# A change to a kernel

A Trainium2 kernel in raw Bass. Each change is traced through the code before it is run; then its result is given, and at the end why.

## The inputs

From the reference program:

~~~python
D_MODEL = 2048
BATCH = 1
SEQ = 512
DEPTH = 1
CHUNK = 64
MIX_WIDTH = D_MODEL
HG_HEADS = 8
HG_HEAD_DIM = 128
HG_WIDTH = HG_HEADS * HG_HEAD_DIM
ATT_HEADS = 8
ATT_HEAD_DIM = 128
ATT_WIDTH = ATT_HEADS * ATT_HEAD_DIM
LEFT_CHUNKS = 8
BAND = (LEFT_CHUNKS + 1) * CHUNK
REL_CLIP = 128
D_FF = 5632
CONV_WIDTH = 3
PLE_DIM = 256
EPS = 1e-6
IN_SPLITS = (HG_WIDTH, HG_WIDTH, HG_WIDTH, HG_WIDTH, ATT_WIDTH, ATT_WIDTH, ATT_WIDTH)
IN_COLS = sum(IN_SPLITS)
kernel_name = "hybrid_hgrn2_chunkattn_convffn_ple"
_drawn_inputs = setup_inputs
def setup_inputs(seed: int = 0) -> dict:
    key = jax.random.key(seed)
    ks = jax.random.split(key, 20)
    f32 = jnp.float32
    nrm = lambda k, shape, s: jax.random.normal(k, shape, f32) * s
    return {
        "x": nrm(ks[0], (BATCH, SEQ, D_MODEL), 1.0),
        "p": nrm(ks[1], (DEPTH, BATCH, SEQ, PLE_DIM), 1.0),
        "norm_mix": 1.0 + nrm(ks[2], (DEPTH, D_MODEL), 0.02),
        "w_in": nrm(ks[3], (DEPTH, D_MODEL, IN_COLS), D_MODEL ** -0.5),
        "lb_logits": nrm(ks[4], (DEPTH + 1, HG_WIDTH), 0.5),
        "hg_norm": 1.0 + nrm(ks[5], (DEPTH, HG_HEAD_DIM), 0.02),
        "rel_bias": nrm(ks[6], (DEPTH, ATT_HEADS, 2 * REL_CLIP + 1), 0.5),
        "w_out": nrm(ks[7], (DEPTH, MIX_WIDTH, D_MODEL), MIX_WIDTH ** -0.5),
        "norm_ffn": 1.0 + nrm(ks[8], (DEPTH, D_MODEL), 0.02),
        "w_up": nrm(ks[9], (DEPTH, D_MODEL, 2 * D_FF), D_MODEL ** -0.5),
        "conv_w": nrm(ks[10], (DEPTH, CONV_WIDTH, 2 * D_FF), CONV_WIDTH ** -0.5),
        "conv_b": nrm(ks[11], (DEPTH, 2 * D_FF), 0.02),
        "w_down": nrm(ks[12], (DEPTH, D_FF, D_MODEL), D_FF ** -0.5),
        "norm_ple": 1.0 + nrm(ks[13], (DEPTH, D_MODEL), 0.02),
        "w_ple_gate": nrm(ks[14], (DEPTH, D_MODEL, D_MODEL), D_MODEL ** -0.5),
        "w_ple_proj": nrm(ks[15], (DEPTH, PLE_DIM, D_MODEL), PLE_DIM ** -0.5),
        "final_norm": 1.0 + nrm(ks[16], (D_MODEL,), 0.02),
    }
def setup_inputs(seed=0):
    import zlib
    import numpy as np
    out = dict(_drawn_inputs(seed))
    spreads = {}
    factors = {'norm_mix': 4.549,
     'hg_norm': 5.919,
     'norm_ffn': 12.469,
     'conv_b': 12.382,
     'norm_ple': 200.0,
     'final_norm': 24.528,
     'p': 8.0,
     'w_ple_gate': 8.0,
     'w_ple_proj': 8.0}
    for name, (base, spread) in spreads.items():
        noise = np.random.default_rng([zlib.crc32(name.encode()), seed]).standard_normal(out[name].shape)
        drawn = base * np.exp(spread * noise) if base else spread * noise
        out[name] = __import__('jax').numpy.asarray(drawn.astype(out[name].dtype))
    for name, factor in factors.items():
        out[name] = (out[name] * factor).astype(out[name].dtype)
    return out
~~~

## The kernel

This version passes the check below. Parts that the changes do not touch are left out, as marked.

~~~python
from contextlib import ExitStack
import concourse.bass as bass
from concourse import mybir
F32 = mybir.dt.float32
F32R = mybir.dt.float32r
U32 = mybir.dt.uint32
ALU = mybir.AluOpType
ACT = mybir.ActivationFunctionType
AX = mybir.AxisListType
P = 128
S = 512
D = 2048
KT = D // P
HEADS = 8
NJ = 7
UK = 8
FFT = 5632 // P
GROUPS = 4
FG = FFT // GROUPS
PK = 2
CT = S // P
LEVELS = 8
EPS = 1e-6
LOWEST = -3.3895314e38
SU = 2 * NJ
EK = 7
GK = 9
U_OUT = HEADS * SU
U_REST = U_OUT + 8
U_FFN = U_REST + 2 * (KT - 3)
U_GRP = 4 * FG + KT
U_PLE = U_FFN + GROUPS * U_GRP
U_END = U_PLE + 2 * KT
def level_offset(m):
    return 1024 - 1024 // m
def build(nc, xT, gains, w_in, lb_logits, hg_gain, bias_rows, w_early, w_finish, w_out,
          w_up, conv, w_down, w_gate, pT, masks, eye, outT):
    with ExitStack() as ctx:
        def sb(name, shape, dt=F32):
            return ctx.enter_context(nc.sbuf_tensor(name, shape, dt))
        def sem(name):
            return ctx.enter_context(nc.semaphore(name))
# ... lines 43 to 52 left out
        ident = sb("ident", [P, P])
        lbl = sb("lbl", [P, 2, HEADS])
        lb = sb("lb", [P, 6, HEADS])
        lb_now = sb("lb_now", [P, 2])
        hgn = sb("hgn", [P, 1])
# ... lines 58 to 64 left out
        def at(name, off, shape, dt=F32):
            return nc.alloc_sbuf_tensor_at(name, shape, dt, offset=off)
# ... lines 67 to 107 left out
        prob = [at(f"prob{i}", o + 2048 * i, [P, S]) for i in range(2)]; o += 4096
        bias = at("bias", o, [P, HEADS, 2 * P]); o += 8192
        assert o <= RH + 32768
        pt = [ctx.enter_context(nc.psum_tensor(f"pt{i}", [P, S], F32)) for i in range(3)]
        pl = [ctx.enter_context(nc.psum_tensor(f"pl{i}", [P, S], F32)) for i in range(2)]
        px = ctx.enter_context(nc.psum_tensor("px", [P, S], F32))
        py = ctx.enter_context(nc.psum_tensor("py", [P, S], F32))
        ps = ctx.enter_context(nc.psum_tensor("ps", [P, S], F32))
# ... lines 116 to 121 left out
        gain_in = sem("gain_in")
        const_in = sem("const_in")
        bias_in = sem("bias_in")
        p_in = sem("p_in")
        consts = sem("consts")
# ... lines 127 to 133 left out
        h_final = sem("h_final")
        lb_step = sem("lb_step")
        lb_exp = sem("lb_exp")
        bias_cut = sem("bias_cut")
        hg_in = sem("hg_in")
        lb_set = sem("lb_set")
        hg_upd = sem("hg_upd")
        lvl_done = sem("lvl_done")
# ... lines 142 to 180 left out
        def wait(eng, s, value):
            if not (isinstance(value, int) and value <= 0):
                eng.wait_ge(s, value)
        def bank(hh, j):
            if isinstance(hh, int) and hh == 0 and j in (2, 3):
                return pl[j - 2]
            return pt[2 if j == 6 else j % 2]
        def odd_blocks(ap, m):
            return ap.rearrange("p (b two m) -> p b two m", two=2, m=m)[:, :, 1, :]
        def wait_apart(eng, s, value):
            if isinstance(value, int):
                wait(eng, s, value)
            else:
                ready = eng.snap(value)
                eng.wait_ge(consts, 1)
                eng.wait_ge(s, ready)
# ... lines 197 to 199 left out
            def load(slot, src, width, freed):
                wait(sp, lo_ready, freed)
                sp.dma_start(raw[slot][:, 0:width], src).then_inc(raw_in[slot], 16)
            def load_x(i):
                sp.dma_start(h[:, 2 * i:2 * i + 2, :], xT[:, 2 * i:2 * i + 2, :]).then_inc(x_in[i], 16)
            load_x(0)
            load(0, w_in[0], UK * P, 0)
            for i in range(1, 8):
                load_x(i)
            load(1, w_in[1], UK * P, 0)
            with sp.Fori(1, U_OUT // 2) as i:
                load(0, w_in[2 * i], UK * P, 2 * i - 1)
                load(1, w_in[2 * i + 1], UK * P, 2 * i)
            for e in range(6):
                load(e % 2, w_early[e], EK * P, U_OUT + e - 1)
            load(0, w_finish[:, 0:4 * P], 4 * P, U_OUT + 5)
            load(1, w_finish[:, 4 * P:6 * P], 2 * P, U_OUT + 6)
            sp.wait_ge(y_hg, HEADS)
            sp.wait_ge(y_att, HEADS)
            load_x(0)
            load_x(1)
            load(0, w_out[0], UK * P, U_REST - 1)
            load(1, w_out[1], UK * P, U_REST)
            for i in range(2, 5):
                load_x(i)
            load(0, w_out[2], UK * P, U_REST + 1)
            for i in range(5, 8):
                load_x(i)
            load(1, w_out[3], UK * P, U_REST + 2)
            with sp.Fori(2, KT - 3) as i:
                load(0, w_out[2 * i], UK * P, U_REST + 2 * i - 1)
                load(1, w_out[2 * i + 1], UK * P, U_REST + 2 * i)
            with sp.Fori(0, GROUPS) as g:
                with sp.Fori(0, 2 * FG) as i:
                    load(0, w_up[g * (4 * FG) + 2 * i], UK * P, U_FFN + U_GRP * g + 2 * i - 1)
                    load(1, w_up[g * (4 * FG) + 2 * i + 1], UK * P, U_FFN + U_GRP * g + 2 * i)
                with sp.Fori(0, KT // 2) as i:
                    load(0, w_down[g * KT + 2 * i], FG * P, U_FFN + U_GRP * g + 4 * FG + 2 * i - 1)
                    load(1, w_down[g * KT + 2 * i + 1], FG * P, U_FFN + U_GRP * g + 4 * FG + 2 * i)
            load(0, w_gate[0], GK * P, U_PLE - 1)
            load(1, w_gate[1], GK * P, U_PLE)
            sp.wait_ge(unit_done, U_PLE)
            sp.dma_start(p_raw[:], pT).then_inc(p_in, 16)
            with sp.Fori(1, KT) as i:
                load(0, w_gate[2 * i], GK * P, U_PLE + 2 * i - 1)
                load(1, w_gate[2 * i + 1], GK * P, U_PLE + 2 * i)
            for i in range(8):
                sp.wait_ge(res_ready, 2 * i + 2)
                sp.dma_start(outT[:, 2 * i:2 * i + 2, :], result[:, 2 * i:2 * i + 2, :]).then_inc(stored, 16)
            sp.wait_ge(stored, 8 * 16)
        @block.gpsimd
        def _(pool):
            nc.gpsimd.memset(ones[:], 1.0)
            nc.gpsimd.memset(eps[:], EPS).then_inc(consts, 1)
            for r in range(4):
                wait(pool, ms_done, r)
                nc.gpsimd.memset(sq_sum[:], 0.0).then_inc(sq_added, 1)
                with pool.Fori(0, KT // 2) as i:
                    for b in range(2):
                        n = r * (KT + 1) + 2 * i + b
                        pool.wait_ge(sq_ready, r * KT + 2 * i + b + 1)
                        pool.wait_ge(sq_added, n + 1)
                        nc.gpsimd.tensor_tensor(sq_sum[:], sq_sum[:], sq[b][:], ALU.add).then_inc(sq_added, 1)
        @block.scalar
        def _(act):
            def split(n, slot, width, count=None):
                act.wait_ge(raw_in[slot], 16 * count)
                wait(act, unit_done, n - 1)
                nc.scalar.activation(w_hi[slot][:, 0:width], raw[slot][:, 0:width], ACT.Copy).then_inc(hi_ready, 1)
            def norm_high(m, dst, g):
                nc.scalar.activation(dst[:, bass.ds(m, 1), :], h[:, bass.ds(m, 1), :], ACT.Copy,
                                     scale=gain[:, g, bass.ds(m, 1)]).then_inc(nh_ready, 1)
            def square(m, b):
                nc.scalar.activation(sq[b][:], h[:, bass.ds(m, 1), :], ACT.Square).then_inc(sq_ready, 1)
            def norm_root(r):
                act.wait_ge(ms_done, r + 1)
                nc.scalar.activation(root[:], px[:], ACT.Sqrt, bias=eps[:], scale=1.0 / D).then_inc(root_ready, 1)
            act.dma_start(gain[:], gains).then_inc(gain_in, 16)
            act.wait_ge(gain_in, 16)
            act.wait_ge(consts, 1)
            for m in range(KT):
                if m % 2 == 0:
                    act.wait_ge(x_in[m // 2], 16)
                norm_high(m, a_hi, 0)
                if m == 0:
                    split(0, 0, UK * P, 1)
            split(1, 1, UK * P, 1)
            act.dma_start(ident[:], eye).then_inc(const_in, 16)
            act.dma_start(lbl[:], lb_logits).then_inc(const_in, 16)
            act.dma_start(hgn[:], hg_gain).then_inc(const_in, 16)
            act.dma_start(mask[:], masks).then_inc(const_in, 16)
            act.dma_start(conv_c[:], conv).then_inc(const_in, 16)
            for m in range(KT):
                wait(act, sq_added, m if m > 1 else 0)
                square(m, m % 2)
                if m in (4, 12):
                    split(2 + m // 8, m // 8, UK * P, 2)
            act.wait_ge(nl_ready, KT)
            act.wait_ge(sq_ready, KT)
            act.wait_ge(lb_step, 1)
            nc.scalar.activation(lb[:, 1:3, :], lb[:, 1:3, :], ACT.Exp).then_inc(lb_exp, 1)
            act.dma_start(bias[:], bias_rows).then_inc(bias_in, 16)
            def mix(g, s):
                if s == 0:
                    act.wait_ge(evac_done, NJ * g + NJ)
                    nc.scalar.activation(fg[:, 0:S], stage[0][:], ACT.Sigmoid)
                    nc.scalar.activation(k[:], stage[0][:], ACT.Sigmoid, scale=-1.0)
                    nc.scalar.activation(q[:], stage[1][:], ACT.Silu)
                    nc.scalar.activation(gate[:], stage[3][:], ACT.Silu).then_inc(hg_in, 1)
                if s == 1:
                    act.wait_ge(vt_done, g + 1)
                    nc.scalar.activation(v_hg[:].rearrange("p c d -> p (c d)"), px[:], ACT.Copy).then_inc(v_copied, 1)
                    nc.scalar.activation(v_att[:].rearrange("p c d -> p (c d)"), py[:], ACT.Copy).then_inc(v_copied, 1)
                if 2 <= s <= 5:
                    t = s - 2
                    act.wait_ge(pt_done, CT * g + t + 1)
                    nc.scalar.activation(prob_t[:, 0:t + 1, t * P:(t + 1) * P],
                                         py[:, 0:(t + 1) * P].rearrange("p (j t) -> p j t", t=P),
                                         ACT.Copy).then_inc(pt_copied, 1)
                if 1 <= s <= 4:
                    t = s - 1
                    act.wait_ge(sc_max, CT * g + t + 1)
                    nc.scalar.activation(prob[t % 2][:, 0:(t + 1) * P], prob[t % 2][:, 0:(t + 1) * P], ACT.Exp,
                                         bias=neg_max[:, t % 2:t % 2 + 1],
                                         accum_out=row_sum[:, t % 2:t % 2 + 1]).then_inc(sc_exp, 1)
                if s == 6:
                    act.wait_ge(att_out, g + 1)
                    nc.scalar.activation(y[:, bass.ds(2 * g + 1, 1), :], py[:], ACT.Copy).then_inc(y_att, 1)
                if s == 9:
                    act.wait_ge(kt_done, g + 1)
                    nc.scalar.activation(k_tok[:].rearrange("p c d -> p (c d)"), px[:], ACT.Copy).then_inc(kt_copied, 1)
                if s == 11:
                    act.wait_ge(hg_og, g + 1)
                    nc.scalar.activation(o_sq[:], py[:], ACT.Square).then_inc(hg_sq, 1)
                if s == 12:
                    act.wait_ge(hg_ms, g + 1)
                    nc.scalar.activation(o_rs[:], px[:], ACT.Sqrt, bias=eps[:], scale=1.0 / P).then_inc(hg_root, 1)
            def y_split(kk):
                nc.scalar.activation(y_hi[:, kk, :], y[:, kk, :], ACT.Copy).then_inc(yh_ready, 1)
            def pair(hh, mixing):
                for s in range(SU):
                    if mixing or s >= 4:
                        split(SU * hh + s, s % 2, UK * P, NJ * hh + s // 2 + 1)
                    if s >= 1 and mixing:
                        mix(hh - 1, s - 1)
                    if not mixing and s == 7:
                        norm_root(0)
            pair(0, False)
            with act.Fori(1, HEADS) as hh:
                pair(hh, True)
            split(U_OUT, 0, EK * P, U_OUT // 2 + 1)
            for s in range(13):
                if s in (3, 5, 7, 9):
                    e = (s + 1) // 2
                    split(U_OUT + e, e % 2, EK * P, (U_OUT + e) // 2 + 1)
                if s == 11:
                    split(U_OUT + 6, 0, 4 * P, U_OUT // 2 + 4)
                mix(HEADS - 1, s)
                if s == 0:
                    split(U_OUT + 1, 1, EK * P, U_OUT // 2 + 1)
                for kk in range(4 * s, min(4 * s + 4, KT - 2)):
                    y_split(kk)
            act.wait_ge(y_hg, HEADS)
            y_split(KT - 2)
            y_split(KT - 1)
            split(U_OUT + 7, 1, 2 * P, U_OUT // 2 + 4)
            def after_h(r, m, b, g, dst):
                wait_apart(act, h_final, (r - 1) * KT + m + 1)
                wait(act, sq_added, r * (KT + 1) + m)
                if dst is not None:
                    norm_high(m, dst, g)
                square(m, b)
            def out_splits(m):
                n = U_REST + 2 * (m - 3)
                split(n, 0, UK * P, U_REST // 2 + m - 2)
                split(n + 1, 1, UK * P, U_REST // 2 + m - 2)
            out_splits(3)
            act.wait_ge(yl_ready, KT)
            for m in range(3):
                after_h(1, m, m % 2, 1, n_hi)
            with act.Fori(2, KT // 2) as i:
                for b in range(2):
                    out_splits(2 * i + b)
                    after_h(1, 2 * i + b - 1, (b + 1) % 2, 1, n_hi)
            def up_pair(g, i, head=None, root=False):
                n = U_FFN + U_GRP * g + 4 * i
                c = U_FFN // 2 + U_GRP // 2 * g + 2 * i
                split(n, 0, UK * P, c + 1)
                split(n + 1, 1, UK * P, c + 1)
                if head:
                    head()
                else:
                    finish_value(g, i - 1)
                split(n + 2, 0, UK * P, c + 2)
                split(n + 3, 1, UK * P, c + 2)
                if root:
                    norm_root(1)
                act.wait_ge(cg_step, 4 * (FG * g + i) + 4)
                nc.scalar.activation(s_gate[:], c_gate[:], ACT.Silu).then_inc(silu_done, 1)
            def finish_value(g, i):
                wait_apart(act, cv_step, 5 * (FG * g + i) + 5)
                nc.scalar.activation(f_hi[:, bass.ds(i, 1), :], f_act[:], ACT.Copy).then_inc(fh_ready, 1)
            def down(g, last):
                n = U_FFN + U_GRP * g + 4 * FG
                c = (U_FFN + 4 * FG) // 2 + U_GRP // 2 * g
                split(n, 0, FG * P, c + 1)
                finish_value(g, FG - 1)
                split(n + 1, 1, FG * P, c + 1)
                def two(i):
                    for b in range(2):
                        split(n + 2 * i + b, b, FG * P, c + i + 1)
                        if last:
                            after_h(2, 2 * i + b - 2, b, 2, n_hi)
                with act.Fori(1, KT // 2) as i:
                    two(i)
            up_pair(0, 0, lambda: after_h(1, KT - 1, 1, 1, n_hi), True)
            with act.Fori(1, FG) as i:
                up_pair(0, i)
            down(0, False)
            with act.Fori(1, GROUPS - 1) as g:
                up_pair(g, 0, lambda: None)
                with act.Fori(1, FG) as i:
                    up_pair(g, i)
                down(g, False)
            up_pair(GROUPS - 1, 0, lambda: None)
            with act.Fori(1, FG) as i:
                up_pair(GROUPS - 1, i)
            down(GROUPS - 1, True)
            def sigmoid(m, b):
                act.wait_ge(gp_ready, m + 1)
                nc.scalar.activation(g_sig[b][:], g_pre[b][:], ACT.Sigmoid).then_inc(gs_ready, 1)
                after_h(3, m, b, 3, None)
            def gate_splits(m):
                split(U_PLE + 2 * m, 0, GK * P, U_PLE // 2 + m + 1)
                split(U_PLE + 2 * m + 1, 1, GK * P, U_PLE // 2 + m + 1)
            gate_splits(0)
            after_h(2, KT - 2, 0, 2, n_hi)
            after_h(2, KT - 1, 1, 2, n_hi)
            act.wait_ge(p_in, 16)
            nc.scalar.activation(p_hi[:], p_raw[:], ACT.Copy).then_inc(ph_ready, 1)
            gate_splits(1)
            norm_root(2)
            sigmoid(0, 0)
            with act.Fori(1, KT // 2) as i:
                for b in range(2):
                    gate_splits(2 * i + b)
                    sigmoid(2 * i + b - 1, (b + 1) % 2)
            sigmoid(KT - 1, 1)
            norm_root(3)
        @block.vector
        def _(dve):
            def split(n, slot, width):
                dve.wait_ge(hi_ready, n + 1)
                nc.vector.tensor_tensor(w_lo[slot][:, 0:width], raw[slot][:, 0:width],
                                        w_hi[slot][:, 0:width].bitcast(F32), ALU.subtract).then_inc(lo_ready, 1)
            def norm_low(c, m, dst, hi, g):
                dve.wait_ge(nh_ready, c + 1)
                nc.vector.scalar_tensor_tensor(dst[:, bass.ds(m, 1), :], h[:, bass.ds(m, 1), :],
                                               gain[:, g, bass.ds(m, 1)],
                                               hi[:, bass.ds(m, 1), :].bitcast(F32),
                                               ALU.mult, ALU.subtract).then_inc(nl_ready, 1)
            def norm_factor(r):
                dve.wait_ge(root_ready, r + 1)
                nc.vector.reciprocal(rstd[:], root[:]).then_inc(rstd_ready, 1)
                dve.wait_ge(rstd_ready, r + 1)
            nc.vector.memset(intra[:], 0.0).then_inc(lvl_masked, 1)
            for m in range(KT):
                norm_low(m, m, a_lo, a_hi, 0)
                if m == 0:
                    split(0, 0, UK * P)
            split(1, 1, UK * P)
            dve.wait_ge(const_in, 5 * 16)
            nc.vector.tensor_tensor(lb[:, 0, :], lbl[:, 0, :], lbl[:, 1, :], ALU.max).then_inc(lb_set, 1)
            dve.wait_ge(lb_set, 1)
            nc.vector.tensor_tensor(lb[:, 1, :], lbl[:, 0, :], lb[:, 0, :], ALU.subtract)
            nc.vector.tensor_tensor(lb[:, 2, :], lbl[:, 1, :], lb[:, 0, :], ALU.subtract).then_inc(lb_step, 1)
            dve.wait_ge(lb_exp, 1)
            nc.vector.tensor_tensor(lb[:, 3, :], lb[:, 1, :], lb[:, 2, :], ALU.add).then_inc(lb_step, 1)
            dve.wait_ge(lb_step, 2)
            nc.vector.reciprocal(lb[:, 3, :], lb[:, 3, :]).then_inc(lb_step, 1)
            dve.wait_ge(lb_step, 3)
            nc.vector.tensor_tensor(lb[:, 4, :], lb[:, 1, :], lb[:, 3, :], ALU.mult).then_inc(lb_step, 1)
            dve.wait_ge(lb_step, 4)
            nc.vector.tensor_scalar(lb[:, 5, :], lb[:, 4, :], -1.0, 1.0, ALU.mult, ALU.add).then_inc(lb_step, 1)
            dve.wait_ge(lb_step, 5)
            dve.wait_ge(bias_in, 16)
            nc.vector.memset(bias[0:64, :, P + 64:2 * P], LOWEST).then_inc(bias_cut, 1)
            def evac(hh, j):
                dve.wait_ge(unit_done, SU * hh + 2 * j + 2)
                if j in (0, 1, 3):
                    wait(dve, hg_in, hh)
                elif j == 2:
                    wait(dve, vt_done, hh)
                elif j < 6:
                    wait(dve, sc_done, CT * hh)
                nc.vector.tensor_tensor(stage[j][:], bank(hh, j)[:], rstd[:],
                                        ALU.mult).then_inc(evac_done, 1)
            def softmax_head(g, t):
                dve.wait_ge(sc_done, CT * g + t + 1)
                if t >= 2:
                    dve.wait_ge(pt_done, CT * g + t - 1)
                dst = prob[t % 2]
                scale = float(P) ** -0.5
                if t >= 2:
                    nc.vector.tensor_scalar(dst[:, 0:(t - 1) * P], ps[:, 0:(t - 1) * P], scale,
                                            bias_now[:, 0:1], ALU.mult, ALU.add)
                lo = max(t - 1, 0) * P
                nc.vector.scalar_tensor_tensor(dst[:, lo:(t + 1) * P], ps[:, lo:(t + 1) * P], scale,
                                               bias[:, bass.ds(g, 1), (P if t == 0 else 0):2 * P],
                                               ALU.mult, ALU.add).then_inc(sc_read, 1)
                dve.wait_ge(sc_read, CT * g + t + 1)
                nc.vector.tensor_reduce(neg_max[:, t % 2:t % 2 + 1], dst[:, 0:(t + 1) * P], AX.X, ALU.max,
                                        negate=True).then_inc(sc_max, 1)
            def softmax_tail(g, t):
                dve.wait_ge(sc_exp, CT * g + t + 1)
                nc.vector.reciprocal(row_inv[:, t % 2:t % 2 + 1], row_sum[:, t % 2:t % 2 + 1]).then_inc(sc_inv, 1)
                dve.wait_ge(sc_inv, CT * g + t + 1)
                nc.vector.tensor_scalar(prob[t % 2][:, 0:(t + 1) * P], prob[t % 2][:, 0:(t + 1) * P],
                                        row_inv[:, t % 2:t % 2 + 1], None, ALU.mult).then_inc(sc_prob, 1)
            def halves(buf, off, m):
                return buf[:, off:off + S].rearrange("p (b two m) -> p b two m", two=2, m=m)
            def mix(g, s):
                if 1 <= s <= 4:
                    softmax_head(g, s - 1)
                if s == 0:
                    nc.vector.tensor_copy(lb_now[:], lb[:, 4:6, bass.ds(g, 1)].rearrange("p a b -> p (a b)"))
                    nc.vector.tensor_copy(bias_now[:], bias[:, bass.ds(g, 1), 0:1].rearrange("p a b -> p (a b)")).then_inc(lb_set, 1)
                    dve.wait_ge(hg_in, g + 1)
                    dve.wait_ge(lb_set, g + 2)
                    nc.vector.tensor_scalar(k[:], k[:], lb_now[:, 1:2], None, ALU.mult)
                    nc.vector.tensor_scalar(fg[:, 0:S], fg[:, 0:S], lb_now[:, 1:2], lb_now[:, 0:1],
                                            ALU.mult, ALU.add).then_inc(hg_upd, 1)
                if 1 <= s <= LEVELS:
                    lvl = s - 1
                    dve.wait_ge(lvl_done, LEVELS * g + lvl + 1)
                    dve.wait_ge(hg_upd, 9 * g + s)
                    dve.wait_ge(lvl_masked, LEVELS * g + s)
                    if s == 1:
                        nc.vector.tensor_tensor(q[:], q[:], fg[:, 0:S], ALU.mult).then_inc(hg_upd, 1)
                    else:
                        m = 2 ** (s - 2)
                        nb = S // m
                        f_m = fg[:, level_offset(m):level_offset(m) + nb].rearrange("p (b two) -> p b two", two=2)
                        qv, kv = halves(q, 0, m), halves(k, 0, m)
                        nc.vector.tensor_tensor(qv[:, :, 1, :], qv[:, :, 1, :],
                                                f_m[:, :, 0:1].to_broadcast([P, nb // 2, m]), ALU.mult)
                        nc.vector.tensor_tensor(kv[:, :, 0, :], kv[:, :, 0, :],
                                                f_m[:, :, 1:2].to_broadcast([P, nb // 2, m]), ALU.mult)
                        nxt = level_offset(2 * m)
                        nc.vector.tensor_tensor(fg[:, nxt:nxt + nb // 2], f_m[:, :, 0], f_m[:, :, 1],
                                                ALU.mult).then_inc(hg_upd, 1)
                    if lvl == 0:
                        nc.vector.copy_predicated(
                            intra[:], mask[:, None, 0:P].bitcast(U32).to_broadcast([P, CT, P]),
                            pl[0][:].rearrange("p (c t) -> p c t", t=P)).then_inc(lvl_masked, 1)
                    else:
                        m = 2 ** (lvl - 1)
                        off = P + (lvl - 1) * P // 2
                        nc.vector.copy_predicated(
                            intra[:].rearrange("p c (b two m) -> p c b two m", two=2, m=m)[:, :, :, 1, :],
                            mask[:, off:off + P // 2].bitcast(U32).rearrange("p (o b m) -> p o b m", o=1, m=m)
                            .to_broadcast([P, CT, P // (2 * m), m]),
                            pl[lvl % 2][:, 0:S // 2].rearrange("p (c b m) -> p c b m", c=CT, m=m)
                        ).then_inc(lvl_masked, 1)
                if s == 10:
                    dve.wait_ge(kv_done, g + 1)
                    t128 = level_offset(P)
                    nc.vector.tensor_copy(state[:, 0, :], px[:, 0:P]).then_inc(st_step, 1)
                    for c in (1, 2):
                        dve.wait_ge(st_step, 3 * g + c)
                        nc.vector.scalar_tensor_tensor(state[:, c, :], state[:, c - 1, :], fg[:, t128 + c:t128 + c + 1],
                                                       px[:, c * P:(c + 1) * P], ALU.mult, ALU.add).then_inc(st_step, 1)
                if s == 11:
                    dve.wait_ge(hg_out, g + 1)
                    nc.vector.scalar_tensor_tensor(og[:], py[:], hgn[:, 0:1], gate[:], ALU.mult, ALU.mult).then_inc(hg_og, 1)
                if s == 12:
                    dve.wait_ge(hg_root, g + 1)
                    nc.vector.reciprocal(o_rs[:], o_rs[:]).then_inc(hg_rs, 1)
                    dve.wait_ge(hg_rs, g + 1)
                    dve.wait_ge(hg_og, g + 1)
                    nc.vector.tensor_tensor(y[:, bass.ds(2 * g, 1), :], og[:], o_rs[:], ALU.mult).then_inc(y_hg, 1)
                if 1 <= s <= 4:
                    softmax_tail(g, s - 1)
            def y_split(kk):
                dve.wait_ge(yh_ready, kk + 1)
                nc.vector.tensor_tensor(y_lo[:, kk, :], y[:, kk, :], y_hi[:, kk, :].bitcast(F32),
                                        ALU.subtract).then_inc(yl_ready, 1)
            def pair(hh, mixing):
                for s in range(SU):
                    if mixing and s >= 3 and s % 2 == 1:
                        evac(hh, (s - 3) // 2)
                    if not mixing and s >= 7:
                        if s == 7:
                            norm_factor(0)
                        for j in {7: (0, 1), 8: (2,), 9: (3,), 11: (4,), 13: (5,)}.get(s, ()):
                            evac(hh, j)
                    if mixing and s == 1:
                        evac(hh - 1, NJ - 1)
                    if mixing or s >= 2:
                        split(SU * hh + s, s % 2, UK * P)
                    if s >= 1 and mixing:
                        mix(hh - 1, s - 1)
            pair(0, False)
            with dve.Fori(1, HEADS) as hh:
                pair(hh, True)
            split(U_OUT, 0, EK * P)
            evac(HEADS - 1, NJ - 1)
            for s in range(13):
                if s in (3, 5, 7, 9):
                    e = (s + 1) // 2
                    split(U_OUT + e, e % 2, EK * P)
                if s == 11:
                    split(U_OUT + 6, 0, 4 * P)
                mix(HEADS - 1, s)
                if s == 0:
                    split(U_OUT + 1, 1, EK * P)
                for kk in range(4 * s, min(4 * s + 4, KT - 2)):
                    y_split(kk)
            y_split(KT - 2)
            y_split(KT - 1)
            split(U_OUT + 7, 1, 2 * P)
            def out_tile(m, bank, done):
                dve.wait_ge(unit_done, done)
                nc.vector.tensor_tensor(h[:, bass.ds(m, 1), :], h[:, bass.ds(m, 1), :], bank[:],
                                        ALU.add).then_inc(h_final, 1)
                norm_low(KT + m, m, n_lo, n_hi, 1)
            split(U_REST, 0, UK * P)
            split(U_REST + 1, 1, UK * P)
            dve.wait_ge(x_in[0], 32)
            out_tile(0, pt[0], U_REST - 1)
            out_tile(1, pt[1], U_REST - 1)
            dve.wait_ge(x_in[1], 32)
            out_tile(2, pt[2], U_REST)
            for i in range(2, 8):
                dve.wait_ge(x_in[i], 32)
            with dve.Fori(2, KT // 2) as i:
                for b in range(2):
                    m = 2 * i + b
                    n = U_REST + 2 * (m - 3)
                    split(n, 0, UK * P)
                    split(n + 1, 1, UK * P)
                    out_tile(m - 1, pt[(b + 1) % 2], n)
            def conv_tile(u, c, steps, count, col, bank, done):
                dve.wait_ge(unit_done, done)
                nc.vector.tensor_tensor(u[:, 2:2 + S], pt[bank][:], rstd[:], ALU.mult).then_inc(steps, 1)
                dve.wait_ge(steps, count + 1)
                nc.vector.tensor_scalar(c[:], u[:, 2:2 + S], conv_c[:, bass.ds(col, 1), 2:3],
                                        conv_c[:, bass.ds(col, 1), 3:4], ALU.mult, ALU.add).then_inc(steps, 1)
                for tap in (1, 0):
                    dve.wait_ge(steps, count + 3 - tap)
                    nc.vector.scalar_tensor_tensor(c[:], u[:, tap:tap + S], conv_c[:, bass.ds(col, 1), tap:tap + 1],
                                                   c[:], ALU.mult, ALU.add).then_inc(steps, 1)
            def gate_tile(g, i):
                t = FG * g + i
                wait(dve, silu_done, t)
                conv_tile(u_gate, c_gate, cg_step, 4 * t, 2 * t, 0, U_FFN + U_GRP * g + 4 * i + 2)
            def value_tile(g, i):
                t = FG * g + i
                conv_tile(u_val, c_val, cv_step, 5 * t, 2 * t + 1, 1, U_FFN + U_GRP * g + 4 * i + 4)
                dve.wait_ge(cv_step, 5 * t + 4)
                dve.wait_ge(silu_done, t + 1)
                nc.vector.tensor_tensor(f_act[:], s_gate[:], c_val[:], ALU.mult).then_inc(cv_step, 1)
                dve.wait_ge(fh_ready, t + 1)
                nc.vector.tensor_tensor(f_lo[:, bass.ds(i, 1), :], f_act[:], f_hi[:, bass.ds(i, 1), :].bitcast(F32),
                                        ALU.subtract).then_inc(fl_ready, 1)
            def down_tile(g, m, b, last):
                dve.wait_ge(unit_done, U_FFN + U_GRP * g + 4 * FG + m + 1)
                nc.vector.tensor_tensor(h[:, bass.ds(m, 1), :], h[:, bass.ds(m, 1), :], pt[b][:],
                                        ALU.add).then_inc(h_final if last else down_read, 1)
                if last:
                    norm_low(2 * KT + m, m, n_lo, n_hi, 2)
            def up_pair(g, i, head=None, factor=False):
                n = U_FFN + U_GRP * g + 4 * i
                split(n, 0, UK * P)
                if head:
                    head(0)
                split(n + 1, 1, UK * P)
                if head:
                    head(1)
                else:
                    value_tile(g, i - 1)
                split(n + 2, 0, UK * P)
                split(n + 3, 1, UK * P)
                if factor:
                    norm_factor(1)
                gate_tile(g, i)
            def down(g, last):
                n = U_FFN + U_GRP * g + 4 * FG
                split(n, 0, FG * P)
                value_tile(g, FG - 1)
                split(n + 1, 1, FG * P)
                with dve.Fori(1, KT // 2) as i:
                    for b in range(2):
                        split(n + 2 * i + b, b, FG * P)
                        down_tile(g, 2 * i + b - 2, b, last)
            def first_ffn(b):
                if b:
                    out_tile(KT - 1, pt[1], U_FFN)
                    nc.vector.memset(u_gate[:, 0:2], 0.0)
                    nc.vector.memset(u_val[:, 0:2], 0.0)
# ... lines 700 to 712 left out
            def ple_tile(m, b):
                dve.wait_ge(unit_done, U_PLE + 2 * m + 2)
                nc.vector.tensor_tensor(g_pre[b][:], pt[b][:], rstd[:], ALU.mult).then_inc(gp_ready, 1)
                dve.wait_ge(gs_ready, m + 1)
                nc.vector.tensor_tensor(g_sig[b][:], g_sig[b][:], pl[b][:], ALU.mult).then_inc(gm_ready, 1)
                dve.wait_ge(gm_ready, m + 1)
                nc.vector.tensor_tensor(h[:, bass.ds(m, 1), :], h[:, bass.ds(m, 1), :], g_sig[b][:],
                                        ALU.add).then_inc(h_final, 1)
            def gate_splits(m):
                split(U_PLE + 2 * m, 0, GK * P)
                split(U_PLE + 2 * m + 1, 1, GK * P)
# ... lines 724 to 726 left out
            dve.wait_ge(ph_ready, 1)
            nc.vector.tensor_tensor(p_lo[:], p_raw[:], p_hi[:].bitcast(F32), ALU.subtract).then_inc(pl_ready, 1)
            gate_splits(1)
            norm_factor(2)
# ... lines 731 to 737 left out
            for m in range(KT):
                nc.vector.scalar_tensor_tensor(result[:, m, :], h[:, m, :], gain[:, 3, m:m + 1], rstd[:],
                                               ALU.mult, ALU.mult).then_inc(res_ready, 1)
        @block.tensor
        def _(pe):
            def blocks(out, slot, ks, hi, lo, k0, first, last, ready=None, at=0, done=True):
                for kk in range(ks):
                    if ready is not None:
                        pe.wait_ge(ready[0], ready[1] + k0 + kk + 1)
                    w1 = w_hi[slot][:, (at + kk) * P:(at + kk + 1) * P]
                    w2 = w_lo[slot][:, (at + kk) * P:(at + kk + 1) * P]
                    nc.tensor.matmul(out, w1, hi[:, k0 + kk, :], start=first and kk == 0, stop=False)
                    nc.tensor.matmul(out, w1, lo[:, k0 + kk, :], start=False, stop=False)
                    mm = nc.tensor.matmul(out, w2, hi[:, k0 + kk, :], start=False, stop=last and kk == ks - 1)
                if done:
                    mm.then_inc(unit_done, 1)
            def norm_sum(r):
                pe.wait_ge(sq_added, (KT + 1) * (r + 1))
                nc.tensor.matmul(px[:], ones[:], sq_sum[:], start=True, stop=True).then_inc(ms_done, 1)
            def mix(g, s):
# ... lines 758 to 817 left out
                if s == 11:
                    pe.wait_ge(hg_sq, g + 1)
                    nc.tensor.matmul(px[:], ones[:], o_sq[:], start=True, stop=True).then_inc(hg_ms, 1)
            def pair(hh, mixing):
                for s in range(SU):
                    j = s // 2
                    pe.wait_ge(lo_ready, SU * hh + s + 1)
                    if s % 2 == 0:
                        if not mixing:
                            wait(pe, evac_done, j - 3 if j in (4, 5) else 0)
                        elif j == 6:
                            pe.wait_ge(evac_done, NJ * hh)
                        elif j < 2:
                            pe.wait_ge(evac_done, NJ * hh - 2 + j)
                        else:
                            pe.wait_ge(evac_done, NJ * hh + j - 1)
                    blocks(bank(hh, j)[:], s % 2, UK, a_hi, a_lo, (s % 2) * UK,
                           s % 2 == 0, s % 2 == 1, (nl_ready, 0) if (not mixing and s < 2) else None)
                    if mixing:
                        mix(hh - 1, s)
                    elif s == 5:
                        norm_sum(0)
# ... lines 840 to 842 left out
            for s in range(12):
                mix(HEADS - 1, s)
                e, late = s // 2, s % 2
                if not late:
                    pe.wait_ge(lo_ready, U_OUT + e + 1)
                if s in (0, 4, 8):
                    pe.wait_ge(evac_done, NJ * (HEADS - 1) + 5 + s // 4)
                blocks(pt[e // 2][:], e % 2, 3 if late else 4, y_hi, y_lo, (e % 2) * EK + 4 * late,
                       e % 2 == 0 and not late, False, (yl_ready, 0) if e < 2 else None,
                       at=4 * late, done=bool(late))
            pe.wait_ge(lo_ready, U_OUT + 7)
# ... lines 854 to 857 left out
            def out_units(m, b):
                pe.wait_ge(h_final, m - 1)
                for u in range(2):
                    pe.wait_ge(lo_ready, U_REST + 2 * (m - 3) + u + 1)
                    blocks(pt[b][:], u, UK, y_hi, y_lo, u * UK, u == 0, u == 1)
# ... lines 863 to 866 left out
            def up_pair(g, i, first=False, waits=None):
                n = U_FFN + U_GRP * g + 4 * i
                for b in range(2):
# ... lines 870 to 875 left out
                    for u in range(2):
                        pe.wait_ge(lo_ready, n + 2 * b + u + 1)
                        blocks(pt[b][:], u, UK, n_hi, n_lo, u * UK, u == 0, u == 1,
                               (nl_ready, KT) if first and b == 0 else None)
                    if first and b == 0:
                        norm_sum(1)
            def down(g, last):
# ... lines 883 to 910 left out
            def gate_units(m, b, first=False):
                pe.wait_ge(h_final, 2 * KT + m - 1)
                pe.wait_ge(lo_ready, U_PLE + 2 * m + 1)
                ready = (nl_ready, 2 * KT) if first else None
                blocks(pt[b][:], 0, GK, n_hi, n_lo, 0, True, False, ready)
                pe.wait_ge(lo_ready, U_PLE + 2 * m + 2)
                blocks(pt[b][:], 1, KT - GK, n_hi, n_lo, GK, False, True, ready, done=False)
                if first:
                    norm_sum(2)
                    pe.wait_ge(pl_ready, 1)
                blocks(pl[b][:], 1, PK, p_hi, p_lo, 0, True, True, at=KT - GK)
# ... lines 922 to 927 left out
def kernel(x, p, norm_mix, w_in, lb_logits, hg_norm, rel_bias, w_out, norm_ffn,
# ... lines 929 to 937 left out
    def units(w, kt):
        rows, cols = w.shape
        g = rows // (P * kt)
        return w.reshape(g, kt, P, cols // P, P).transpose(3, 0, 2, 1, 4).reshape(cols // P, g, P, kt * P)
# ... lines 942 to 972 left out
    args = [nc.dram_tensor(n, a.shape, mybir.dt.from_np(a.dtype), kind="ExternalInput").ap() for n, a in ins.items()]
    out = nc.dram_tensor("out_t", (P, KT, S), F32, kind="ExternalOutput").ap()
# ... lines 975 to 978 left out
~~~

## The check

Each version is built for the chip and then run in the instruction-level simulator with its race detector on. The run must end, and the outputs must be finite and agree with the reference within bounds. A version can fail by a data race, a semaphore race, a deadlock, NaN or inf, wrong values, a read of memory that it has not written, or a refusal by the build. The simulator fills memory that was never written with NaN and refuses most reads of bytes that still belong to an earlier tile.

## Change 1, to the kernel above

~~~diff
--- before.py
+++ after.py
@@ -292,8 +292,9 @@
             for m in range(KT):
                 wait(act, sq_added, m if m > 1 else 0)
                 square(m, m % 2)
-                if m in (4, 12):
-                    split(2 + m // 8, m // 8, UK * P, 2)
+                if m in (0, 1, 5, 9, 13):
+                    n = 2 + (0, 1, 5, 9, 13).index(m)
+                    split(n, n % 2, UK * P, n // 2 + 1)
             act.wait_ge(nl_ready, KT)
             act.wait_ge(sq_ready, KT)
             act.wait_ge(lb_step, 1)
@@ -338,7 +339,7 @@
                 nc.scalar.activation(y_hi[:, kk, :], y[:, kk, :], ACT.Copy).then_inc(yh_ready, 1)
             def pair(hh, mixing):
                 for s in range(SU):
-                    if mixing or s >= 4:
+                    if mixing or s >= 7:
                         split(SU * hh + s, s % 2, UK * P, NJ * hh + s // 2 + 1)
                     if s >= 1 and mixing:
                         mix(hh - 1, s - 1)
@@ -468,22 +469,23 @@
                 if m == 0:
                     split(0, 0, UK * P)
             split(1, 1, UK * P)
-            dve.wait_ge(const_in, 5 * 16)
-            nc.vector.tensor_tensor(lb[:, 0, :], lbl[:, 0, :], lbl[:, 1, :], ALU.max).then_inc(lb_set, 1)
-            dve.wait_ge(lb_set, 1)
-            nc.vector.tensor_tensor(lb[:, 1, :], lbl[:, 0, :], lb[:, 0, :], ALU.subtract)
-            nc.vector.tensor_tensor(lb[:, 2, :], lbl[:, 1, :], lb[:, 0, :], ALU.subtract).then_inc(lb_step, 1)
-            dve.wait_ge(lb_exp, 1)
-            nc.vector.tensor_tensor(lb[:, 3, :], lb[:, 1, :], lb[:, 2, :], ALU.add).then_inc(lb_step, 1)
-            dve.wait_ge(lb_step, 2)
-            nc.vector.reciprocal(lb[:, 3, :], lb[:, 3, :]).then_inc(lb_step, 1)
-            dve.wait_ge(lb_step, 3)
-            nc.vector.tensor_tensor(lb[:, 4, :], lb[:, 1, :], lb[:, 3, :], ALU.mult).then_inc(lb_step, 1)
-            dve.wait_ge(lb_step, 4)
-            nc.vector.tensor_scalar(lb[:, 5, :], lb[:, 4, :], -1.0, 1.0, ALU.mult, ALU.add).then_inc(lb_step, 1)
-            dve.wait_ge(lb_step, 5)
-            dve.wait_ge(bias_in, 16)
-            nc.vector.memset(bias[0:64, :, P + 64:2 * P], LOWEST).then_inc(bias_cut, 1)
+            def head_constants():
+                dve.wait_ge(const_in, 5 * 16)
+                nc.vector.tensor_tensor(lb[:, 0, :], lbl[:, 0, :], lbl[:, 1, :], ALU.max).then_inc(lb_set, 1)
+                dve.wait_ge(lb_set, 1)
+                nc.vector.tensor_tensor(lb[:, 1, :], lbl[:, 0, :], lb[:, 0, :], ALU.subtract)
+                nc.vector.tensor_tensor(lb[:, 2, :], lbl[:, 1, :], lb[:, 0, :], ALU.subtract).then_inc(lb_step, 1)
+                dve.wait_ge(lb_exp, 1)
+                nc.vector.tensor_tensor(lb[:, 3, :], lb[:, 1, :], lb[:, 2, :], ALU.add).then_inc(lb_step, 1)
+                dve.wait_ge(lb_step, 2)
+                nc.vector.reciprocal(lb[:, 3, :], lb[:, 3, :]).then_inc(lb_step, 1)
+                dve.wait_ge(lb_step, 3)
+                nc.vector.tensor_tensor(lb[:, 4, :], lb[:, 1, :], lb[:, 3, :], ALU.mult).then_inc(lb_step, 1)
+                dve.wait_ge(lb_step, 4)
+                nc.vector.tensor_scalar(lb[:, 5, :], lb[:, 4, :], -1.0, 1.0, ALU.mult, ALU.add).then_inc(lb_step, 1)
+                dve.wait_ge(lb_step, 5)
+                dve.wait_ge(bias_in, 16)
+                nc.vector.memset(bias[0:64, :, P + 64:2 * P], LOWEST).then_inc(bias_cut, 1)
             def evac(hh, j):
                 dve.wait_ge(unit_done, SU * hh + 2 * j + 2)
                 if j in (0, 1, 3):
@@ -588,6 +590,10 @@
                 for s in range(SU):
                     if mixing and s >= 3 and s % 2 == 1:
                         evac(hh, (s - 3) // 2)
+                    if not mixing and s == 7:
+                        head_constants()
+                    if not mixing and s >= 2:
+                        split(s, s % 2, UK * P)
                     if not mixing and s >= 7:
                         if s == 7:
                             norm_factor(0)
@@ -595,7 +601,7 @@
                             evac(hh, j)
                     if mixing and s == 1:
                         evac(hh - 1, NJ - 1)
-                    if mixing or s >= 2:
+                    if mixing:
                         split(SU * hh + s, s % 2, UK * P)
                     if s >= 1 and mixing:
                         mix(hh - 1, s - 1)
~~~

### Trace

1. Hunks, in order.
   - ScalarE square loop: splits at m = 0, 1, 5, 9, 13 for n = 2..6, where it had n = 2, 3 at m = 4, 12. Touches `raw`, `w_hi`, `raw_in`, `unit_done`, `hi_ready`.
   - ScalarE `pair`: head 0 splits from s = 7, where it had s = 4.
   - VectorE: the constants become `head_constants()`. Touches `lbl`, `lb`, `bias`, `const_in`, `lb_set`, `lb_step`, `lb_exp`, `bias_in`, `bias_cut`.
   - VectorE `pair`: for head 0, `head_constants()` at s = 7, and `split(s)` ahead of the evacuations.
   - VectorE `pair`: the old trailing split is kept for `mixing` only.

2. Indices. `(0, 1, 5, 9, 13).index(m)` gives n = 2, 3, 4, 5, 6, slots 0, 1, 0, 1, 0, counts 2, 2, 3, 3, 4. `pair(0, False)` then splits 7..13 with count `s // 2 + 1`. Units 0 and 1 come from the start, so ScalarE issues 0..13 once each, in order. VectorE issues 0 and 1 at the start and 2..13 in `pair`. The wait `hi_ready, n + 1` therefore means the same split on both engines.

3. First trips: can ScalarE at m = 0 wait on something behind itself? `split(2)` waits `raw_in[0]` at 32 and `unit_done` at 1. The load of `w_in[2]` waits `lo_ready` 1, from VectorE's `split(0)`, which needs `hi_ready` 1 and `nh_ready` 1. Unit 0 needs `lo_ready` 1 and `nl_ready` 1..8. All sixteen `norm_high` calls precede this loop on ScalarE, so `nl_ready` reaches 16 with no further ScalarE work. At m = 1, `split(3)` waits `unit_done` 2; unit 1 needs `lo_ready` 2 and `nl_ready` 9..16. VectorE's `split(1)` follows the norm loop directly. Both trips proceed.

4. Middle trips. At m = 5, `split(4)` needs `unit_done` 3, so unit 2, so VectorE `split(2)` with `hi_ready` 3. VectorE reaches it without `head_constants`, which now stands at s = 7. Had the constants stayed ahead of `split(2)`, VectorE would have waited there for `lb_exp`, which ScalarE raises only after this loop; the new order removes that cycle. At m = 9, `split(5)` needs unit 3. At m = 13, `split(6)` needs `unit_done` 5 and the load of `w_in[6]` (`lo_ready` 5). TensorE's rule for j = 2 and 3 is `wait(pe, evac_done, 0)`, which emits nothing, and those tiles go to `pl[0]` and `pl[1]`. Units 4..7 thus need no evacuation.

5. Does `norm_sum(0)` cross with the new split at m = 13? TensorE issues it after unit 5 and waits `sq_added` 17, so squares 14 and 15 must be issued. These stand behind `split(6)`, which needs only unit 4. Unit 4 is ahead of `norm_sum` on TensorE. From other engines, GpSimd's additions depend on `sq_ready` alone. Square reuse is unchanged: at m, `sq_added >= m` covers the memset and additions 0..m-2, hence the last reader of `sq[m % 2]`.

6. The constants against the ScalarE queue. After the loop ScalarE waits `nl_ready` 16, `sq_ready` 16, `lb_step` 1. VectorE has by then splits 2..6, all issuable from the loop's `hi_ready` 3..7. At s = 7 it runs `head_constants`, raises `lb_step` to 1 and waits `lb_exp`. ScalarE runs Exp, then issues the `bias` DMA, then enters `pair(0)`. VectorE's waits on `lb_exp` and `bias_in` are therefore met before ScalarE needs anything more from it: `split(7)` on ScalarE waits `unit_done` 6, given by unit 5 before `norm_sum`, and `raw_in[1]` at 64, whose load waits `lo_ready` 6. The two queues do not cross.

7. Next is s = 7 on VectorE: `split(7)`, then `norm_factor(0)`. It waits `root_ready` 1, from `norm_root(0)` after ScalarE's `split(7)`, which waits `ms_done` 1. Evacuations 0 and 1 then need `unit_done` 2 and 4. So `evac_done` becomes 2.

8. Is a split ahead of an evacuation a cycle for later s?
   - s = 8: `split(8)` needs `unit_done` 7 (unit 6, no bank wait); then evacuation 2 (`unit_done` 6).
   - s = 9: `split(9)` needs unit 7, whose `lo_ready` 8 came at s = 7; then evacuation 3 (`unit_done` 8).
   - s = 10: `split(10)` needs unit 8, j = 4, bank `pt[0]`, `evac_done` 1: held since s = 7.
   - s = 11: `split(11)` needs unit 9; evacuation 4 waits `unit_done` 10.
   - s = 12: `split(12)` needs unit 10, j = 5, `evac_done` 2: held.
   - s = 13: `split(13)` needs unit 11; evacuation 5 waits `unit_done` 12.
   
   No split depends on an evacuation placed after it. The second head begins with TensorE's `evac_done` 5, already reached, and VectorE's `evac(0, 6)` at s = 1 waits `unit_done` 14.

9. Buffers. ScalarE overwrites `w_hi[slot]` for n only after `unit_done >= n - 1`, when unit n-2, its last reader, is done. VectorE's `w_lo[slot]` write follows `hi_ready` n+1, so it inherits that wait. `raw[slot]` is refilled after `lo_ready` n-1, past both readers of unit n-2. Earlier issue changes none of this. In PSUM, `pt[0]` and `pt[1]` are rewritten only after `evac_done` 1 and 2, and `pl` is not rewritten in head 0. `px` is written by `norm_sum(0)` and read by `norm_root(0)`.

10. Moved constants: do all readers still come later? `lbl`, `hgn`, `mask` and `ident` arrive under `const_in` 80, waited in `head_constants`, before evacuation 0. Apart from the chain in `head_constants` and ScalarE's Exp, which waits `lb_step` 1, the printed readers of `lb`, `hgn` and `mask` are in `mix`, first in `mix(0)`, after `pair(0)`. The `bias` DMA keeps its waits on `nl_ready` and `sq_ready`, so earlier reads of `h` are finished should the two share bytes; the layout lines are left out. The `bias` memset precedes the `lb_set` increment whose wait at `g + 2` = 2 precedes the first `softmax_head`. The Trainium skill warns in its VectorE page that back-to-back dependent VectorE operations need a wait; the chain through `lb_set` 1 and `lb_step` 2..5 moved whole, each with its wait. The two subtractions into `lb[:, 1, :]` and `lb[:, 2, :]` do not depend on each other, and Exp waits on the second; VectorE is an in-order queue.

11. Semaphores: each moved increment stays on its engine with the same total: `lb_step` 5, `lb_set` 1, `hi_ready` and `lo_ready` 14 for head 0. Different DMAs on one `raw_in[slot]` are kept apart by the `lo_ready` gate. `bias_cut` has no printed waiter; TensorE's `mix` is partly left out, yet it is first called for head 1, after the increment's place. No operand changes its shape, dtype or start partition; `bias[0:64]` still starts at partition 0.

12. Forecast: the version should run to its end with the same values. The riskiest new access is ScalarE's early write of `w_hi` in the square loop while TensorE is still on units 0..4, closed by `wait(act, unit_done, n - 1)`. The riskiest wait, `lb_exp` at s = 7, is closed by splits 2..6 preceding it. What remains uncertain is the left-out buffer layout.

Verdict before the run: it passes the check (chance of passing: 93 in 100).

### Result

The version passed the check.

## Why change 1 passed

A near version deadlocked:

~~~text
DeadlockException: Deadlock detected!
simulate(): machine quiescent with 44 timeline(s) still parked — deadlock:
  core 0 I-1468: parked on SemWait { wait: SyncWait { sync_type: semaphore, id: 128, ant_name: Some("lb_exp"), wait_mode: sem_ge_imm, wait_value: Some(1), wait_reg: None }, receive_overhead_ns: 7 }
  core 0 I-3040: parked on SemWait { wait: SyncWait { sync_type: semaphore, id: 103, ant_name: Some("lo_ready"), wait_mode: sem_ge_imm, wait_value: Some(3), wait_reg: None }, receive_overhead_ns: 29 }
[cut]
~~~

From that version to this one:

~~~diff
--- before.py
+++ after.py
@@ -470,20 +470,21 @@
                     split(0, 0, UK * P)
             split(1, 1, UK * P)
-            dve.wait_ge(const_in, 5 * 16)
-            nc.vector.tensor_tensor(lb[:, 0, :], lbl[:, 0, :], lbl[:, 1, :], ALU.max).then_inc(lb_set, 1)
-            dve.wait_ge(lb_set, 1)
-            nc.vector.tensor_tensor(lb[:, 1, :], lbl[:, 0, :], lb[:, 0, :], ALU.subtract)
-            nc.vector.tensor_tensor(lb[:, 2, :], lbl[:, 1, :], lb[:, 0, :], ALU.subtract).then_inc(lb_step, 1)
-            dve.wait_ge(lb_exp, 1)
-            nc.vector.tensor_tensor(lb[:, 3, :], lb[:, 1, :], lb[:, 2, :], ALU.add).then_inc(lb_step, 1)
-            dve.wait_ge(lb_step, 2)
-            nc.vector.reciprocal(lb[:, 3, :], lb[:, 3, :]).then_inc(lb_step, 1)
-            dve.wait_ge(lb_step, 3)
-            nc.vector.tensor_tensor(lb[:, 4, :], lb[:, 1, :], lb[:, 3, :], ALU.mult).then_inc(lb_step, 1)
-            dve.wait_ge(lb_step, 4)
-            nc.vector.tensor_scalar(lb[:, 5, :], lb[:, 4, :], -1.0, 1.0, ALU.mult, ALU.add).then_inc(lb_step, 1)
-            dve.wait_ge(lb_step, 5)
-            dve.wait_ge(bias_in, 16)
-            nc.vector.memset(bias[0:64, :, P + 64:2 * P], LOWEST).then_inc(bias_cut, 1)
+            def head_constants():
+                dve.wait_ge(const_in, 5 * 16)
+                nc.vector.tensor_tensor(lb[:, 0, :], lbl[:, 0, :], lbl[:, 1, :], ALU.max).then_inc(lb_set, 1)
+                dve.wait_ge(lb_set, 1)
+                nc.vector.tensor_tensor(lb[:, 1, :], lbl[:, 0, :], lb[:, 0, :], ALU.subtract)
+                nc.vector.tensor_tensor(lb[:, 2, :], lbl[:, 1, :], lb[:, 0, :], ALU.subtract).then_inc(lb_step, 1)
+                dve.wait_ge(lb_exp, 1)
+                nc.vector.tensor_tensor(lb[:, 3, :], lb[:, 1, :], lb[:, 2, :], ALU.add).then_inc(lb_step, 1)
+                dve.wait_ge(lb_step, 2)
+                nc.vector.reciprocal(lb[:, 3, :], lb[:, 3, :]).then_inc(lb_step, 1)
+                dve.wait_ge(lb_step, 3)
+                nc.vector.tensor_tensor(lb[:, 4, :], lb[:, 1, :], lb[:, 3, :], ALU.mult).then_inc(lb_step, 1)
+                dve.wait_ge(lb_step, 4)
+                nc.vector.tensor_scalar(lb[:, 5, :], lb[:, 4, :], -1.0, 1.0, ALU.mult, ALU.add).then_inc(lb_step, 1)
+                dve.wait_ge(lb_step, 5)
+                dve.wait_ge(bias_in, 16)
+                nc.vector.memset(bias[0:64, :, P + 64:2 * P], LOWEST).then_inc(bias_cut, 1)
             def evac(hh, j):
                 dve.wait_ge(unit_done, SU * hh + 2 * j + 2)
@@ -590,4 +591,6 @@
                     if mixing and s >= 3 and s % 2 == 1:
                         evac(hh, (s - 3) // 2)
+                    if not mixing and s == 7:
+                        head_constants()
                     if not mixing and s >= 2:
                         split(s, s % 2, UK * P)
~~~

The easiest place to break is the wait on `lb_exp`. ScalarE raises it only after the whole square loop, and that loop now contains `split` for units 2 to 6. At m = 5, `split(4)` waits `raw_in[0]` at 48 and `unit_done` at 3. The load behind the first needs `lo_ready` 3, and so does unit 2 on TensorE. Only VectorE's `split(2)` raises that.

In the near version VectorE ran the constants straight after `split(1)`, so `dve.wait_ge(lb_exp, 1)` stood ahead of `split(2)`. The message shows I-1468 parked on `lb_exp` at 1 and I-3040 parked on `lo_ready` at 3. The second is likely TensorE's wait for unit 2, since the value is an immediate. ScalarE's own park is in the cut part; likely it is `split(4)`.

In this version `if not mixing and s == 7:` calls `head_constants()` after splits 2 to 6, so every VectorE split the loop needs is issued before the wait. In the kernel before the change, the loop held only units 2 and 3, which need `lo_ready` no higher than 2, so the early constants were safe there. The deciding rule is in the code: each engine's stream stops at its waits, so what raises a semaphore must not depend on work behind that wait. The message confirms it.

The trace in hindsight. The forecast was right. Step 4 decided it: it named the near version's cycle before the run ("Had the constants stayed ahead of `split(2)`"), and step 6 closed the new order. The recounts agree: units 2 to 6 with counts 2, 2, 3, 3, 4, `lo_ready` 5 for the load of `w_in[6]`, `raw_in[1]` 64 for `split(7)`, and `evac_done` 1 and 2 for units 8 and 10. Step 10 left buffer sharing by `bias` to the left-out layout, and step 11 left a possible waiter on `bias_cut` to unprinted lines; the pass settles both for the simulator only. Step 10 also closed the two subtractions before Exp on queue order alone; behaviour there on a chip is not run.

To carry over. When splits are pulled forward into a loop on one engine, list what each needs from the other engines, and check that none of it stands behind a wait on a semaphore that the first engine raises only after the loop.
